# A change to a kernel

A Trainium2 kernel in raw Bass. Each change is traced through the code before it is run; then its result is given, and at the end why.

## The inputs

From the reference program:

~~~python
D_MODEL = 1024
BATCH = 1
SEQ = 256
DEPTH = 1
HEAD_DIM = 64
ROT_DIM = HEAD_DIM // 4
ROPE_THETA = 500000.0
N_HEADS_A = 8
MOBA_BLOCK = 256
MOBA_TOPK = 3
MOBA_CHUNK = 64
DIL_PAIRS = ((128, 1), (512, 4), (2048, 16))
HEADS_PER_GROUP_B = 4
N_HEADS_B = HEADS_PER_GROUP_B * len(DIL_PAIRS)
WIDTH_A = N_HEADS_A * HEAD_DIM
WIDTH_B = N_HEADS_B * HEAD_DIM
WIDTH_B_OUT = HEADS_PER_GROUP_B * HEAD_DIM
IN_COLS = 3 * WIDTH_A + 3 * WIDTH_B + 2 * D_MODEL
N_EXPERTS = 32
TOP_K = 4
D_FF = D_MODEL
SWIGLU_LIMIT = 7.0
SWIGLU_ALPHA = 1.702
EXPERT_BLOCK = 128
NORM_EPS = 1e-5
kernel_name = "moba_dilated_gated_moe_hybrid"
_drawn_inputs = setup_inputs
def setup_inputs(seed: int = 0) -> dict:
    key = jax.random.key(seed)
    ks = jax.random.split(key, 20)
    f32 = jnp.float32
    nrm = lambda k, shape, s: jax.random.normal(k, shape, f32) * s
    L, D, E, F = DEPTH, D_MODEL, N_EXPERTS, D_FF
    return {
        "x": nrm(ks[0], (BATCH, SEQ, D), 1.0),
        "ln_mix_g": 1.0 + nrm(ks[1], (L, D), 0.02),
        "w_in": nrm(ks[2], (L, D, IN_COLS), D ** -0.5),
        "b_gate_a": nrm(ks[3], (L, D), 0.02),
        "b_gate_b": nrm(ks[4], (L, D), 0.02),
        "w_o_a": nrm(ks[5], (L, WIDTH_A, D), WIDTH_A ** -0.5),
        "w_o_b": nrm(ks[6], (L, WIDTH_B_OUT, D), WIDTH_B_OUT ** -0.5),
        "w_out": nrm(ks[7], (L, D, D), D ** -0.5),
        "ln_ffn_g": 1.0 + nrm(ks[8], (L, D), 0.02),
        "w_router": nrm(ks[9], (L, D, E), D ** -0.5),
        "b_router": nrm(ks[10], (L, E), 0.01),
        "w_gate": nrm(ks[11], (L, E, D, F), D ** -0.5),
        "b_gate": nrm(ks[12], (L, E, F), 0.01),
        "w_up": nrm(ks[13], (L, E, D, F), D ** -0.5),
        "b_up": nrm(ks[14], (L, E, F), 0.01),
        "w_down": nrm(ks[15], (L, E, F, D), F ** -0.5),
        "b_down": nrm(ks[16], (L, E, D), 0.01),
        "ln_final_g": 1.0 + nrm(ks[17], (D,), 0.02),
    }
def setup_inputs(seed=0):
    import zlib
    import numpy as np
    out = dict(_drawn_inputs(seed))
    spreads = {}
    factors = {'b_gate_a': 8.0,
     'b_gate_b': 21.472,
     'b_gate': 23.994,
     'b_up': 34.946,
     'b_down': 22.798,
     'ln_final_g': 23.799,
     'ln_mix_g': 2.675,
     'b_router': 3.093}
    for name, (base, spread) in spreads.items():
        noise = np.random.default_rng([zlib.crc32(name.encode()), seed]).standard_normal(out[name].shape)
        drawn = base * np.exp(spread * noise) if base else spread * noise
        out[name] = __import__('jax').numpy.asarray(drawn.astype(out[name].dtype))
    for name, factor in factors.items():
        out[name] = (out[name] * factor).astype(out[name].dtype)
    return out
~~~

## The kernel

This version passes the check below. Parts that the changes do not touch are left out, as marked.

~~~python
from contextlib import ExitStack
import concourse.bass as bass
from concourse import mybir
P = 128
D = 1024
KT = D // P
SEQ = 256
NB = SEQ // P
HD = 64
HEADS_A = 8
HEADS_G = 4
DILATIONS = (1, 4, 16)
# ... lines 13 to 19 left out
EPS = 1e-5
E = 32
TOP_K = 4
SLOTS = 64
MAX_OVER = SEQ * TOP_K // (SLOTS + 1)
# ... lines 25 to 30 left out
FAR = 4096.0
# ... lines 32 to 39 left out
CHUNK = 512
QK_CHUNKS = {0: 0, 1: 4, 3: 8, 4: 12, 5: 16}
V_CHUNKS = {2: (0, 512), 6: (512, 512), 7: (1024, 256)}
GATE_CHUNK0 = 8
# ... lines 44 to 51 stand in the diff
def shape_constants():
    import numpy as np
    c = np.zeros((P, N_CONST), np.float32)
    row, col = np.arange(P)[:, None], np.arange(P)[None, :]
    c[:, C_ID:C_ID + P] = row == col
    c[:, C_TRI:C_TRI + P] = row < col
    c[:, C_ONE:C_ONE + P] = 1.0
# ... lines 59 to 64 stand in the diff
        ang = (np.arange(P) + P * b).astype(np.float32)[:, None] * inv.astype(np.float32)[None, :]
        cos, sin = np.cos(ang).astype(np.float32), np.sin(ang).astype(np.float32)
        c[:, C_COS + b * ROT:C_COS + (b + 1) * ROT] = np.concatenate([cos, cos], 1)
        c[:, C_SIN + b * ROT:C_SIN + (b + 1) * ROT] = np.concatenate([-sin, sin], 1)
    m = np.full((P, N_MASK), HIDE, np.float32)
    for b in range(NB):
        keys = P * (b + 1)
        back = (row + P * b) - np.arange(keys)[None, :]
# ... lines 73 to 78 left out
def layer(nc, x, ln_mix_g, w_in, b_gate_a, b_gate_b, w_o_a, w_o_b, w_out, ln_ffn_g, w_router, b_router,
# ... lines 80 to 83 left out
    def sem(name):
        return ctx.enter_context(nc.semaphore(name))
    with ctx:
        wg_at = nc.sbuf_base + (-nc.sbuf_base) % 32
        wg = sb("wg", [P, KT, D])
        wu = sb("wu", [P, KT, D])
        wd = sb("wd", [P, KT, D])
# ... lines 91 to 98 left out
        xs = sb("xs", [P, NB, D])
# ... lines 100 to 113 left out
        work = sb("work", [P, 4608])
# ... lines 115 to 124 left out
        cst = sb("cst", [P, N_CONST])
# ... lines 126 to 134 left out
        stat = sb("stat", [P, 64])
# ... lines 136 to 138 left out
        y_out, g_fin = ring[0][:, 0:NB, :], ring[8][:, 0, :]
# ... lines 140 to 145 left out
        b_dn = [y_bufs[1][0:E, 512 * h:512 * h + 512] for h in range(2)]
        x_g = o_t[:, 3:5, :].rearrange("p a t -> p (a t)").rearrange("p (k c) -> p k c", c=SLOTS)
        a_t = o_t[:, 0:2, :].rearrange("p a t -> p (a t)").rearrange("p (k c) -> p k c", c=SLOTS)
        sel_t = o_t[:, 2, :]
        sel = work[:, 0:128].rearrange("p (b c) -> p b c", c=SLOTS)
        pick_bias = nc.alloc_sbuf_tensor_at("pick_bias", [P, 2 * SLOTS], F32R, offset=work_at + 128 * 4)
        bias_hi = nc.alloc_sbuf_tensor_at("bias_hi", [P, 2, 512], F32R, offset=gates_at)
        sel_p = work[:, 1536:1792].rearrange("p (b c) -> p b c", c=2 * SLOTS)
        iota_o = work[:, 256:320]
        pick = [work[:, at:at + 128].rearrange("p (k e) -> p k e", e=E) for at in (384, 512)]
        pick_p = work[:, 640:768].rearrange("p (k e) -> p k e", e=E)
        logits = work[:, 768:832].rearrange("p (b e) -> p b e", e=E)
        chosen = work[:, 832:896].rearrange("p (b e) -> p b e", e=E)
        prob = work[:, 896:960].rearrange("p (b e) -> p b e", e=E)
        pos = work[:, 960:1024].rearrange("p (b e) -> p b e", e=E)
        prob_t = work[0:E, 1024:1280]
        tab = work[0:E, 1280:1344]
        offs = work[:, 1344:1360]
        top_v = work[:, 1400:1416]
        top_f = work[:, 1416:1424]
        top_e = work[:, 1424:1432]
        top_i = sb("top_i", [P, NB, 8], U32)
        over_i = sb("over_i", [1, 20], I32)
        ps = ctx.enter_context(nc.psum_tensor("ps", [P, 8, 512], F32))
        G, U, X, DN, Y = 0, 1, 2, 3, 4
        PROJ = ((0, 1), (4, 5))
        MIX = (0, 1, 6, 7)
        ident = cst[:, C_ID:C_ID + P]
# ... lines 174 to 179 stand in the diff
        ld_first = [sem(f"ld_first{q}") for q in range(PARTS)]
        ld_chunk = [sem(f"ld_chunk{s}") for s in range(4)]
        ld_wo, ld_wout, ld_gfin, ld_bdn = sem("ld_wo"), sem("ld_wout"), sem("ld_gfin"), sem("ld_bdn")
        ld_ring = [sem(f"ld_ring{s}") for s in range(RING)]
# ... lines 184 to 190 stand in the diff
        x_turned, h_ready, h_lo_ready = sem("x_turned"), sem("h_ready"), sem("h_lo_ready")
        hi_ready, lo_ready = sem("hi_ready"), sem("lo_ready")
        proj_done, proj_read = sem("proj_done"), sem("proj_read")
        rot_step, rotated = sem("rot_step"), sem("rotated")
# ... lines 195 to 200 left out
        mix_step, mix_ready = sem("mix_step"), sem("mix_ready")
        res_ready = sem("res_ready")
        ld_bias, bias_hi_ready, bias_lo_ready = sem("ld_bias"), sem("bias_hi_ready"), sem("bias_lo_ready")
# ... lines 204 to 214 stand in the diff
        sel_step, g_step, u_step, selp_step = sem("sel_step"), sem("g_step"), sem("u_step"), sem("selp_step")
# ... lines 216 to 222 stand in the diff
        win_v = w_in[0].rearrange("(k p) n -> p k n", p=P)
        row_v = [t[0].rearrange("(k p) -> k p", p=P) for t in (ln_mix_g, b_gate_a, b_gate_b)]
        expert_v = [t[0].rearrange("e (j p r) f -> e j p r f", p=P, r=RUN) for t in (w_gate, w_up, w_down)]
# ... lines 226 to 252 left out
        def _(sp):
            sp.dma_start(xs[:, 0, :], x_v[0]).then_inc(ld_x[0], 16)
            def chunk(c):
                if c >= 4:
                    sp.wait_ge(proj_done, NB * (c - 3))
# ... lines 258 to 260 left out
            def piece(n, e):
                m, j = n % PIECES // 2, n % 2
                sp.dma_start(ring[n % RING][:], expert_v[m][e, j]).then_inc(ld_ring[n % RING], 16)
            sp.dma_start(cst[:], consts).then_inc(ld_cst, 16)
            for q in range(PARTS):
                sp.dma_start(slots[0][:, 2 * q:2 * q + 2, :], win_v[:, 2 * q:2 * q + 2, 0:CHUNK]).then_inc(ld_first[q], 16)
            sp.dma_start(xs[:, 1, :], x_v[1]).then_inc(ld_x[1], 16)
            for c in range(1, 4):
                chunk(c)
            for r in range(1, 3):
                sp.dma_start(rows[8 * r:8 * r + 8, :], row_v[r]).then_inc(ld_rows, 16)
            sp.dma_start(rows_f[:], ln_ffn_g[0].rearrange("(j c) -> j c", c=RUN * P)).then_inc(ld_rows, 16)
            chunk(4)
            sp.dma_start(msk, masks).then_inc(ld_msk, 16)
            for part in range(2):
                for h in range(2):
                    at = 2 * E * part + E * h
                    sp.dma_start(bias_raw[at:at + E, 0, :], b_gate[0][:, 512 * h:512 * h + 512]).then_inc(ld_bias, 16)
                    sp.dma_start(bias_raw[at:at + E, 1, :], b_up[0][:, 512 * h:512 * h + 512]).then_inc(ld_bias, 16)
            sp.dma_start(w_rt[:].rearrange("p (j r) e -> p j r e", r=RUN), w_router[0].rearrange("(j p r) e -> p j r e", p=P, r=RUN))\
              .then_inc(ld_small, 16)
            sp.dma_start(b_rt[:], b_router.broadcast_to([P, E])).then_inc(ld_small, 16)
            for c in range(5, N_CHUNKS):
                chunk(c)
            sp.wait_ge(gate_done, 8)
            sp.dma_start(woa, w_o_a[0].rearrange("(k p) n -> p k n", p=P)).then_inc(ld_wo, 16)
            sp.dma_start(wob, w_o_b[0].rearrange("(k p) n -> p k n", p=P)).then_inc(ld_wo, 16)
            for h in range(2):
                sp.wait_ge(gate_done, 12 + 4 * h)
                sp.dma_start(wo[:, 4 * h:4 * h + 4, :], w_out[0].rearrange("(k p) n -> p k n", p=P)[:, 4 * h:4 * h + 4, :])\
                  .then_inc(ld_wout, 16)
            sp.wait_ge(scored, N_UNITS)
            sp.wait_ge(row_max, n_soft[N_UNITS])
            piece(0, 0)
            sp.wait_ge(pv_done, N_UNITS // 2)
            piece(1, 0)
            sp.wait_ge(oproj_done, KT)
            for n in range(2, 6):
                piece(n, 0)
            sp.wait_ge(mix_ready, KT)
            piece(6, 1)
            for h in range(2):
                sp.wait_ge(wo_used, h + 1)
                piece(7 + h, 1)
            for h in range(2):
                sp.dma_start(b_dn[h], b_down[0][:, 512 * h:512 * h + 512]).then_inc(ld_bdn, 16)
            sp.wait_ge(logit_done, NB)
            piece(9, 1)
            for n in range(RING, E * PIECES):
                sp.wait_ge(pieces_used, n - RING + 1)
                piece(n, n // PIECES)
            sp.wait_ge(pieces_used, E * PIECES - 3)
            sp.dma_start(g_fin, ln_final_g.rearrange("(a d) -> a d", a=1).broadcast_to([P, D])).then_inc(ld_gfin, 16)
            sp.wait_ge(over_ready, 1)
            count = sp.value_load(over_i[0:1, 16:17], min_val=0, max_val=MAX_OVER)
            with sp.If(count > 0):
                with sp.Fori(0, count) as k:
                    e = sp.value_load(over_i[0:1, bass.ds(k, 1)], min_val=0, max_val=E - 1)
                    for q in range(PIECES):
                        sp.wait_ge(pieces_used, (k + E - 1) * PIECES + q + 1)
# ... lines 321 to 327 stand in the diff
        def _(pool):
            pool.memset(stat[:, 60:62], -0.5).then_inc(neg_half, 1)
            pool.wait_ge(neg_half, 1)
            for n in range(3 * NB):
                pool.wait_ge(var_ready, n + 1)
                pool.tensor_tensor(stat[:, 12 + n:13 + n], stat[:, 6 + n:7 + n], stat[:, 60:61], ALU.pow)\
                    .then_inc(rstd_ready, 1)
        @block.scalar
        def _(act):
            act.dma_start(rows[0:8, :], row_v[0]).then_inc(ld_mix, 16)
            def split_hi(c, q):
                n = V_CHUNKS[c][1] if c in V_CHUNKS else CHUNK
                act.activation(w_hi[:, c % 2, 2 * q:2 * q + 2, 0:n], slots[c % 4][:, 2 * q:2 * q + 2, 0:n], ACT.Copy)\
# ... lines 341 to 354 left out
            act.activation(work[:, 1024:2048], xs[:, 1, :], ACT.Square, accum_out=stat[:, 1:2]).then_inc(sq_act, 1)
            split_hi_chunk(1)
            qk_seen = 0
            for c in range(8):
                for b in range(NB):
                    act.wait_ge(proj_done, NB * c + b + 1)
                    if c in QK_CHUNKS:
                        if qk_seen >= 2:
                            act.wait_ge(qk_turned, qk_seen - 1)
                        act.activation(stage[b], ps[:, PROJ[c % 2][b], :], ACT.Copy).then_inc(proj_read, 1)
                        qk_seen += 1
                    else:
                        at, n = V_CHUNKS[c]
                        act.activation(v_tok[:, b, at:at + n], ps[:, PROJ[c % 2][b], 0:n], ACT.Copy).then_inc(proj_read, 1)
# ... lines 369 to 374 left out
            def exps(u):
                for n, (b, at, w, _m) in enumerate(unit_rows(u)):
                    s = n_soft[u] + n
                    act.wait_ge(row_max, s + 1)
                    act.activation(probs[u % 2][:, at:at + w], masked[u % 2][:, at:at + w], ACT.Exp,
                                   bias=stat[:, 20 + (s % 4):21 + (s % 4)], scale=SCALE,
                                   accum_out=stat[:, 24 + (s % 4):25 + (s % 4)]).then_inc(exp_done, 1)
            def evac_o(t):
                act.wait_ge(pv_done, tile_end[t] + 1)
                act.activation(o_t[:, t, :], ps[:, 6 + t % 2, 0:SEQ], ACT.Copy).then_inc(o_ready, 1)
            act.wait_ge(ld_bias, 16 * 8)
            act.activation(bias_hi[2 * E:P], bias_raw[2 * E:P], ACT.Copy).then_inc(bias_hi_ready, 1)
            act.activation(bias_tab[0:2 * E], bias_raw[0:2 * E], ACT.Copy).then_inc(bias_hi_ready, 1)
            act.wait_ge(cols_ready, 2)
            act.wait_ge(bias_lo_ready, 1)
# ... lines 390 to 403 left out
            def split_o(t0, t1):
                act.wait_ge(o_ready, t1)
                act.activation(o_hi[:, t0:t1, :], o_t[:, t0:t1, :], ACT.Copy).then_inc(o_hi_ready, 1)
# ... lines 407 to 409 left out
            split_hi(N_CHUNKS + 1, 1)
            evac_o(5)
            split_o(5, 6)
# ... lines 413 to 418 stand in the diff
                               bias=stat[:, 30 + b:31 + b], accum_out=stat[:, 32 + b:33 + b]).then_inc(rt_exp, 1)
            def item_sigmoid(n):
                act.wait_ge(g_ready, n + 1)
                act.activation(sig, g_act, ACT.Sigmoid, scale=ALPHA).then_inc(sig_done, 1)
            def turned_selection(pairs, bank=DN):
                act.wait_ge(sel_turned, pairs)
                act.activation(sel_t, ps[:, bank, 0:SEQ], ACT.Copy).then_inc(sel_t_ready, 1)
            def gathered_out(n):
                act.wait_ge(gathered, n + 1)
                act.activation(x_rows, ps[:, X, :], ACT.Copy).then_inc(x_rows_ready, 1)
            def turned_activation(n):
                act.wait_ge(a_turned, n + 1)
                act.activation(a_t.rearrange("p (h j) c -> p j h c", h=2),
                               ps[:, G, :].rearrange("p (j h c) -> p j h c", h=2, c=SLOTS), ACT.Copy)\
                   .then_inc(a_t_ready, 1)
            def item_out(n, side, y_pair):
                act.wait_ge(pieces_used, n * PIECES + 6)
                for h in range(2):
                    act.activation(y_pair[SLOTS * side:SLOTS * side + SLOTS, 512 * h:512 * h + 512],
                                   ps[SLOTS * h:SLOTS * h + SLOTS, DN, :], ACT.Copy).then_inc(y_ready, 1)
            def pair(i, first=False, last=False):
                for side in range(2):
# ... lines 441 to 446 left out
                    if last and side:
                        turned_selection(E // 2, bank=X)
# ... lines 449 to 451 left out
            act.wait_ge(prob_turned, 1)
            act.activation(prob_t, ps[0:E, DN, 0:SEQ], ACT.Copy).then_inc(prob_t_ready, 1)
# ... lines 454 to 458 left out
            count = act.value_load(over_i[0:1, 16:17], min_val=0, max_val=MAX_OVER)
            with act.If(count > 0):
                with act.Fori(0, count) as k:
                    n = k + E
                    gathered_out(n)
                    item_sigmoid(n)
# ... lines 465 to 476 stand in the diff
                n = in_ap.shape[0]
                return pe.transpose(out_ap, in_ap, ident[0:n, 0:n])
            pe.wait_ge(ld_cst, 16)
# ... lines 480 to 498 left out
            def lo_by_hi(c, b, bank, n, last=False):
                pe.wait_ge(h_lo_ready, 2 * (b + 1))
                for k in range(KT):
                    mm = pe.matmul(ps[:, bank, 0:n], h_lo[:, b, k, :], w_hi[:, c % 2, k, 0:n],
                                   start=False, stop=(last and k == KT - 1))
# ... lines 504 to 587 left out
            def weigh_values(q):
# ... lines 589 to 592 left out
                for n in range(len(unit_blocks(2 * q))):
                    for u in (2 * q, 2 * q + 1):
                        (b, at, kb, v, first, last) = unit_blocks(u)[n]
                        half = unit_out(u)[1]
                        mm = pe.matmul(ps[HD * half:HD * half + HD, 6 + t % 2, P * b:P * b + P],
                                       v_tok[:, kb, v:v + HD], p_t[u % 2][:, at:at + P], start=first, stop=last,
                                       skip_group_check=True)
# ... lines 600 to 628 left out
            for m in range(KT):
# ... lines 630 to 636 left out
                mixer_product(m, range(4, 6), slice(SEQ, 2 * SEQ)).then_inc(oproj_done, 1)
            pe.wait_ge(ld_wout, 32)
            def out_product(b, h, ks=range(KT)):
                for k in ks:
                    if b == 0 and h == 0:
                        pe.wait_ge(mix_ready, k + 1)
                    mm = pe.matmul(ps[:, 2 + 2 * b + h, :], mix_t[:, k, P * b:P * b + P],
                                   wo[:, k, 512 * h:512 * h + 512], start=(k == 0), stop=(k == KT - 1))
                    if (b, h) == (1, 1) and k % 4 == 3:
                        mm.then_inc(wo_used, 1)
                if k == KT - 1 and (b, h) != (1, 1):
                    mm.then_inc(wout_done, 1)
            def turn_residual(b, h):
                pe.wait_ge(res_ready, 2 * b + h + 1)
                if b == 1:
                    pe.wait_ge(h_ready, 4 + h + 1)
                for k in range(4):
                    mm = turn(ps[:, 6 + h, P * k:P * k + P], every_fourth(xs[:, b, 512 * h:512 * h + 512], k))
                mm.then_inc(x_turned, 1)
            def logits_of(b, ks=range(KT)):
                for k in ks:
                    if k % 4 == 0:
                        pe.wait_ge(h_ready, 4 + 2 * b + k // 4 + 1)
                    mm = pe.matmul(ps[:, b, 0:E], h_t[:, k, P * b:P * b + P], w_rt[:, k, :],
                                   start=(k == 0), stop=(k == KT - 1))
                if k == KT - 1:
                    mm.then_inc(logit_done, 1)
            low, high = range(0, 4), range(4, KT)
            for b in range(NB):
                for h in range(2):
                    out_product(b, h, low)
# ... lines 668 to 701 stand in the diff
                return mm
            def turn_gathered(n):
                pe.wait_ge(x_rows_ready, n + 1)
                turn_rows(X, x_rows).then_inc(xg_turned, 1)
            def turn_activation(n):
                pe.wait_ge(act_ready, n + 1)
                turn_rows(G, a_rows).then_inc(a_turned, 1)
            def product(m, e, bank, lhs, bias=True, again=None):
                if bias:
                    if m == 0:
                        pe.wait_ge(pick_ready, e + 1)
                    pe.matmul(ps[:, bank, :], pick_bias[:], bias_tab[:, m, :], start=True, stop=False, skip_group_check=True)
                    if m == 0:
                        pe.wait_ge(xg_ready, e + 1)
                for j in range(2):
                    n = (E if again is not None else e) * PIECES + 2 * m + j
                    pe.wait_ge(ld_ring[n % RING], (n // RING + 1 if again is None else again + (n // RING + 1)) * 16)
                    for r in range(RUN):
                        k = RUN * j + r
                        for h in range(2):
                            mm = pe.matmul(ps[SLOTS * h:SLOTS * h + SLOTS, bank, :], lhs[:, k, :],
                                           ring[n % RING][:, r, 512 * h:512 * h + 512],
                                           start=(k == 0 and not bias), stop=(k == KT - 1), skip_group_check=True)
                    mm.then_inc(pieces_used, 1)
            def down(n, again=None):
                product(2, n, DN, a_t, bias=False, again=again)
            def turn_selection(pairs, outputs, bank=DN):
                if bank == DN:
# ... lines 730 to 734 left out
            def combine(pairs, slots, y_pair, bs=range(NB)):
                pe.wait_ge(sel_t_ready, pairs)
                for b in bs:
                    for h in range(2):
                        mm = pe.matmul(ps[:, Y + 2 * b + h, :], sel_t[0:slots, P * b:P * b + P],
# ... lines 740 to 746 stand in the diff
            mm.then_inc(prob_turned, 1)
            turn_gathered(0)
            pe.wait_ge(nov_ready, 1)
            pe.wait_ge(prob_t_ready, 1)
            pe.matmul(ps[0:E, DN, 0:1], tri[0:E, 0:E], tab[:, 32:33], start=True, stop=True).then_inc(ostart_done, 1)
            def pair(i, first=False, last=False):
                for side in range(2):
                    n = i * 2 + side
                    product(0, n, G, x_g)
                    if not (last and side):
                        gather(n + 1)
                    if side == 0 and not first:
                        turn_selection(i, i * 4)
                    product(1, n, U, x_g)
                    if side == 0 and first:
                        pe.wait_ge(tab_ready, 1)
                        pe.matmul(ps[:, DN, 0:33], ones[0:E, :], tab[:, 0:33], start=True, stop=True).then_inc(tab_done, 1)
# ... lines 764 to 767 left out
                    if last and side:
                        turn_selection(E // 2, 2 * E, bank=X)
                    turn_activation(n)
                    if side == 0 and first:
                        pe.wait_ge(over_ready, 1)
                    elif side == 1:
                        pe.wait_ge(y_ready, i * 4 + 2)
# ... lines 775 to 785 stand in the diff
            pair(E // 2 - 1, last=True)
            pe.wait_ge(y_ready, 2 * E)
            combine(E // 2, P, y_bufs[(E // 2 - 1) % 2])
            count = pe.value_load(over_i[0:1, 16:17], min_val=0, max_val=MAX_OVER)
            with pe.If(count > 0):
                with pe.Fori(0, count) as k:
                    n = k + E
                    gather(n)
                    turn_gathered(n)
                    product(0, n, G, x_g, again=k)
                    product(1, n, U, x_g, again=k)
# ... lines 797 to 800 left out
                    combine(k + (E // 2 + 1), SLOTS, y_bufs[0])
        @block.vector
        def _(dve):
            def variance(n):
                dve.tensor_scalar(stat[:, 6 + n:7 + n], stat[:, n:n + 1], 1.0 / D, EPS, ALU.mult, ALU.add)\
                   .then_inc(var_ready, 1)
            def normalise(n, b):
                dve.wait_ge(rstd_ready, n + 1)
                dve.tensor_scalar(xn[:, b, :], xs[:, b, :], stat[:, 12 + n:13 + n], None, ALU.mult)\
                   .then_inc(xn_ready, 1)
            dve.wait_ge(ld_x[0], 16)
            dve.tensor_tensor_reduce(work[:, 0:1024], xs[:, 0, :], xs[:, 0, :], 1.0, 0.0, ALU.mult, ALU.add,
                                     stat[:, 0:1]).then_inc(sq_done, 1)
# ... lines 814 to 821 left out
            def input_out(b):
                for h in range(2):
                    dve.wait_ge(x_turned, 2 * b + h + 1)
                    dve.tensor_tensor(h_hi[:, b, 4 * h:4 * h + 4, :],
                                      ps[:, 2 + 2 * b + h, :].rearrange("p (k t) -> p k t", t=P),
                                      spread(cols[:, 4 * h:4 * h + 4], (4, P)), ALU.mult).then_inc(h_ready, 1)
                for h in range(2):
                    dve.wait_ge(h_ready, 2 * b + h + 1)
                    for k in range(4 * h, 4 * h + 4):
                        ins = dve.scalar_tensor_tensor(h_lo[:, b, k, :], ps[:, 2 + 2 * b + h, P * (k % 4):P * (k % 4) + P],
# ... lines 832 to 840 left out
            dve.wait_ge(sq_act, 1)
# ... lines 842 to 858 left out
            for c in range(8):
# ... lines 860 to 866 left out
                if c in QK_CHUNKS:
                    for b in range(NB):
# ... lines 869 to 876 left out
                        dve.tensor_tensor(ra, s[:, :, 0:ROT], cos.broadcast_to([P, 8, ROT]), ALU.mult).then_inc(rot_step, 1)
# ... lines 878 to 883 left out
                        dve.tensor_tensor(s[:, :, 0:ROT], ra, rb, ALU.add).then_inc(rotated, 1)
# ... lines 885 to 890 left out
            def row_maxima(u):
# ... lines 892 to 897 left out
                for n, (b, at, w, mk) in enumerate(unit_rows(u)):
                    s = n_soft[u] + n
                    dve.tensor_tensor_reduce(masked[u % 2][:, at:at + w], flat[:, at:at + w], msk[:, mk:mk + w],
                                             1.0, HIDE, ALU.add, ALU.max, stat[:, 28 + n:29 + n]).then_inc(soft_step, 1)
# ... lines 902 to 907 left out
            def divide(u):
                nonlocal soft_steps
                for n, (b, at, w, _m) in enumerate(unit_rows(u)):
                    s = n_soft[u] + n
                    dve.wait_ge(exp_done, s + 1)
                    dve.reciprocal(stat[:, 34 + (s % 4):35 + (s % 4)], stat[:, 24 + (s % 4):25 + (s % 4)]).then_inc(soft_step, 1)
# ... lines 914 to 916 left out
                    dve.tensor_scalar(pr, pr, stat[:, 34 + (s % 4):35 + (s % 4)], None, ALU.mult).then_inc(probs_ready, 1)
# ... lines 918 to 925 left out
            dve.wait_ge(bias_hi_ready, 1)
            dve.tensor_tensor(bias_tab[2 * E:P], bias_raw[2 * E:P], bias_hi[2 * E:P], ALU.subtract).then_inc(bias_lo_ready, 1)
# ... lines 928 to 944 left out
            for m in range(KT):
                dve.wait_ge(gates_ready, 1 if m < 2 else 2)
                dve.wait_ge(oproj_done, m + 1)
                ta, tb = work[:, 512 * (m % 2):512 * (m % 2) + 256], work[:, 512 * (m % 2) + 256:512 * (m % 2) + 512]
                dve.tensor_tensor(ta, ps[:, MIX[m % 4], 0:SEQ], gates[:, 0, m, :], ALU.mult).then_inc(mix_step, 1)
                dve.tensor_tensor(tb, ps[:, MIX[m % 4], SEQ:2 * SEQ], gates[:, 1, m, :], ALU.mult).then_inc(mix_step, 1)
                dve.wait_ge(mix_step, 2 * m + 2)
                dve.tensor_tensor(mix_t[:, m, :], ta, tb, ALU.add).then_inc(mix_ready, 1)
            dve.wait_ge(mix_ready, KT)
            rt = 0
            def step(ins):
                nonlocal rt
                rt += 1
                ins.then_inc(rt_step, 1)
                dve.wait_ge(rt_step, rt)
            def residual(b, h):
                q = slice(512 * h, 512 * h + 512)
                if (b, h) == (1, 1):
                    dve.wait_ge(wo_used, 2)
                else:
# ... lines 965 to 978 stand in the diff
                                  ps[:, 6 + h, :].rearrange("p (k t) -> p k t", t=P),
                                  spread(cols[:, 24 + 4 * h:24 + 4 * h + 4], (4, P)), ALU.mult).then_inc(h_ready, 1)
            def choose(b):
                dve.wait_ge(logit_done, b + 1)
                dve.wait_ge(rstd_ready, NB + b + 1)
                lg, tv = logits[:, b, :], top_v[:, 8 * b:8 * b + 8]
                step(dve.scalar_tensor_tensor(lg, ps[:, b, 0:E], stat[:, 14 + b:15 + b], b_rt[:], ALU.mult, ALU.add))
                step(dve.max(tv, lg))
                dve.tensor_scalar(stat[:, 30 + b:31 + b], tv[:, 0:1], -1.0, None, ALU.mult).then_inc(rt_exp_in, 1)
                step(dve.max_index(top_i[:, b, :], tv, lg))
                step(dve.tensor_copy(top_f[:, 4 * b:4 * b + 4], top_i[:, b, 0:4]))
                step(dve.tensor_tensor(pick[b], iota[:, 0:E].rearrange("p (a e) -> p a e", a=1).broadcast_to([P, TOP_K, E]),
                                       spread(top_f[:, 4 * b:4 * b + 4], (TOP_K, E)), ALU.is_equal))
                dve.tensor_reduce(chosen[:, b, :], pick[b].rearrange("p k e -> p e k"), AX.X, ALU.add).then_inc(chosen_ready, 1)
            def weigh(b):
                dve.wait_ge(rt_exp, b + 1)
                step(dve.reciprocal(stat[:, 40 + b:41 + b], stat[:, 32 + b:33 + b]))
                step(dve.tensor_scalar(top_e[:, 4 * b:4 * b + 4], top_e[:, 4 * b:4 * b + 4], stat[:, 40 + b:41 + b], None, ALU.mult))
                if b:
# ... lines 998 to 1027 stand in the diff
            def at_expert(tab_ap, e):
# ... lines 1029 to 1035 stand in the diff
                dve.tensor_tensor(half, slot_ids, at_expert(pos, e), ALU.is_equal).then_inc(selp_step, 1)
                dve.wait_ge(selp_step, steps)
                return dve.tensor_tensor(half, half, at_expert(prob, e), ALU.mult)
            def select_pair(i):
# ... lines 1040 to 1042 left out
            def gathered_out(n):
                dve.wait_ge(xg_turned, n + 1)
                dve.tensor_tensor(x_g.rearrange("p (h j) c -> p j h c", h=2),
                                  ps[:, X, :].rearrange("p (j h c) -> p j h c", h=2, c=SLOTS),
                                  gain, ALU.mult).then_inc(xg_ready, 1)
            def gate_part(n):
                dve.wait_ge(pieces_used, n * PIECES + 2)
                dve.tensor_scalar(g_act, ps[:, G, :], LIMIT, None, ALU.min).then_inc(g_ready, 1)
                dve.wait_ge(sig_done, n + 1)
                dve.tensor_tensor(g_act, g_act, sig, ALU.mult).then_inc(g_step, 1)
            def up_part(n):
                dve.wait_ge(pieces_used, n * PIECES + 4)
                dve.tensor_scalar(u_act, ps[:, U, :], LIMIT, -LIMIT, ALU.min, ALU.max).then_inc(u_step, 1)
# ... lines 1056 to 1066 stand in the diff
            dve.tensor_reduce(tab[:, 32:33], tab[:, 33:36], AX.X, ALU.add).then_inc(nov_ready, 1)
            dve.wait_ge(nov_ready, 1)
            gathered_out(0)
            dve.wait_ge(ostart_done, 1)
            step(dve.tensor_scalar(tab[:, 36:52], iota[0:E, 0:16], ps[0:E, DN, 0:1], None, ALU.subtract))
            step(dve.tensor_scalar(tab[:, 0:16], tab[:, 36:52], tab[:, 32:33], None, ALU.is_lt))
            step(dve.tensor_scalar(tab[:, 16:32], tab[:, 36:52], 0.0, None, ALU.is_ge))
            step(dve.tensor_tensor(tab[:, 16:32], tab[:, 0:16], tab[:, 16:32], ALU.mult))
            step(dve.tensor_scalar(tab[:, 36:52], tab[:, 36:52], 1.0, float(SLOTS), ALU.add, ALU.mult))
            step(dve.tensor_tensor(tab[:, 0:16], tab[:, 36:52], tab[:, 16:32], ALU.mult))
            dve.tensor_scalar(tab[:, 16:32], tab[:, 16:32], cst[0:E, C_EID:C_EID + 1], None, ALU.mult).then_inc(tab_ready, 1)
            def overflow_out():
                dve.wait_ge(tab_done, 1)
                step(dve.tensor_copy(offs, ps[:, DN, 0:16]))
                dve.tensor_copy(over_i[0:1, 0:17], ps[0:1, DN, 16:33]).then_inc(over_ready, 1)
            def pair(i, first=False, last=False):
                for side in range(2):
                    n = i * 2 + side
                    if not (last and side):
                        select(n + 1, n + 1)
# ... lines 1087 to 1103 left out
            count = dve.value_load(over_i[0:1, 16:17], min_val=0, max_val=MAX_OVER)
            with dve.If(count > 0):
                with dve.Fori(0, count) as k:
# ... lines 1107 to 1109 left out
                    dve.tensor_tensor(iota_o, iota, offs[:, bass.ds(k, 1)].broadcast_to([P, SLOTS]), ALU.add)\
                       .then_inc(fin_step, 1)
                    dve.wait_ge(fin_step, k + 1)
                    ids = iota_o.rearrange("p (a c) -> p a c", a=1).broadcast_to([P, NB, SLOTS])
                    pick_biases(e)
                    select(n, e, ids)
                    select_p(n + 1, 0, e, ids).then_inc(selp_ready, 1)
# ... lines 1117 to 1139 stand in the diff
    import numpy as _np
    import concourse.bacc as _bacc
    from concourse import mybir as _mybir
    from concourse.bass_utils import run_bass_kernel_spmd as _run
# ... lines 1144 to 1150 left out
    out = nc.dram_tensor("out_dram", (1, SEQ, D), _mybir.dt.float32, kind="ExternalOutput").ap()
# ... lines 1152 to 1154 left out
~~~

## The check

Each version is built for the chip and then run in the instruction-level simulator with its race detector on. The run must end, and the outputs must be finite and agree with the reference within bounds. A version can fail by a data race, a semaphore race, a deadlock, NaN or inf, wrong values, a read of memory that it has not written, or a refusal by the build. The simulator fills memory that was never written with NaN and refuses most reads of bytes that still belong to an earlier tile.

## Change 1, to the kernel above

~~~diff
--- before.py
+++ after.py
@@ -44,8 +44,8 @@
 N_CHUNKS = 12
 CHUNK_COL = [0, 512, 1024, 1536, 2048, 2560, 3072, 3584, 3840, 4352, 4864, 5376]
 QA, KA, QB, KB = 0, 4, 8, 14
-C_ID, C_TRI, C_ONE, C_IOTA, C_EID, C_COS, C_SIN, C_PAIR = 0, 128, 256, 384, 448, 449, 481, 513
-N_CONST = 577
+C_ID, C_TRI, C_ONE, C_IOTA, C_EID, C_COS, C_SIN, C_PAIR, C_FAR, C_IOTF = 0, 128, 256, 384, 448, 449, 481, 513, 577, 705
+N_CONST = 769
 MASK_A = [(0, 128), (128, 256)]
 MASK_B = [(384, 384), (768, 768)]
 N_MASK = 1536
@@ -59,6 +59,8 @@
     c[:, C_IOTA:C_IOTA + 64] = np.arange(64)
     c[:, C_EID] = np.arange(P)
     c[:, C_PAIR:C_PAIR + 64] = row % 64 == np.arange(64)[None, :]
+    c[:, C_FAR:C_FAR + P] = c[:, C_TRI:C_TRI + P] + FAR * c[:, C_ID:C_ID + P]
+    c[:, C_IOTF:C_IOTF + 64] = np.arange(64) + FAR
     half = ROT // 2
     inv = np.float32(500000.0) ** (-np.arange(half, dtype=np.float32) / np.float32(half))
     for b in range(NB):
@@ -174,6 +176,7 @@
         tri = cst[:, C_TRI:C_TRI + P]
         ones = cst[:, C_ONE:C_ONE + P]
         iota = cst[:, C_IOTA:C_IOTA + 64]
+        tri_far, iota_far = cst[:, C_FAR:C_FAR + P], cst[:, C_IOTF:C_IOTF + 64]
         pairs_id = cst[:, C_PAIR:C_PAIR + 64].rearrange("p (h e) -> p h e", e=E)
         ld_x = [sem(f"ld_x{b}") for b in range(NB)]
         ld_mix, ld_cst, ld_msk, ld_rows, ld_small = sem("ld_mix"), sem("ld_cst"), sem("ld_msk"), sem("ld_rows"), sem("ld_small")
@@ -184,7 +187,7 @@
         wo_used = sem("wo_used")
         o_hi_ready, o_lo_ready = sem("o_hi_ready"), sem("o_lo_ready")
         oproj_done, wout_done = sem("oproj_done"), sem("wout_done")
-        sq_act = sem("sq_act")
+        sq_act, sq_res, sq_fin = sem("sq_act"), sem("sq_res"), sem("sq_fin")
         sq_done, var_ready, rstd_ready, xn_ready = sem("sq_done"), sem("var_ready"), sem("rstd_ready"), sem("xn_ready")
         neg_half = sem("neg_half")
         rows_turned, cols_ready = sem("rows_turned"), sem("cols_ready")
@@ -204,11 +207,12 @@
         logit_done, rt_step = sem("logit_done"), sem("rt_step")
         rt_exp_in, rt_exp = sem("rt_exp_in"), sem("rt_exp")
         chosen_ready, prob_ready = sem("chosen_ready"), sem("prob_ready")
-        pos_done, prob_turned, prob_t_ready = sem("pos_done"), sem("prob_turned"), sem("prob_t_ready")
+        pos0_done, pos_done, prob_turned, prob_t_ready = sem("pos0_done"), sem("pos_done"), sem("prob_turned"), sem("prob_t_ready")
         count_done, nov_ready, ostart_done, tab_ready, tab_done, over_ready = (
             sem("count_done"), sem("nov_ready"), sem("ostart_done"), sem("tab_ready"), sem("tab_done"), sem("over_ready"))
         pieces_used = sem("pieces_used")
         pick_ready = sem("pick_ready")
+        first_sel = sem("first_sel")
         sel_ready, gathered, x_rows_ready = sem("sel_ready"), sem("gathered"), sem("x_rows_ready")
         xg_turned, xg_ready = sem("xg_turned"), sem("xg_ready")
         g_ready, sig_done, act_ready = sem("g_ready"), sem("sig_done"), sem("act_ready")
@@ -216,7 +220,7 @@
         a_turned, a_t_ready, y_ready = sem("a_turned"), sem("a_t_ready"), sem("y_ready")
         selp_ready, sel_turned, sel_t_ready = sem("selp_ready"), sem("sel_turned"), sem("sel_t_ready")
         combined = sem("combined")
-        fin_sum = sem("fin_sum")
+        y_gained, fin_act = sem("y_gained"), sem("fin_act")
         fin_step, fin_ready, stored = sem("fin_step"), sem("fin_ready"), sem("stored")
         x_v = x[0].rearrange("(b p) d -> b p d", p=P)
         out_v = out[0].rearrange("(b p) d -> b p d", p=P)
@@ -321,7 +325,10 @@
                         piece(E * PIECES + q, e)
             for b in range(NB):
                 for h in range(2):
-                    sp.wait_ge(fin_ready, 2 * b + h + 1)
+                    if (b, h) == (1, 1):
+                        sp.wait_ge(fin_act, 1)
+                    else:
+                        sp.wait_ge(fin_ready, 2 * b + h + 1)
                     sp.dma_start(out_v[b][:, 512 * h:512 * h + 512], y_out[:, b, 512 * h:512 * h + 512]).then_inc(stored, 16)
             sp.wait_ge(stored, 32 * NB)
         @block.gpsimd
@@ -413,6 +420,13 @@
             act.wait_ge(gate_read, 16)
             for v in (gates[:, :, 0:2, :], gates[:, :, 2:KT, :]):
                 act.activation(v, v, ACT.Sigmoid).then_inc(gates_ready, 1)
+            for n in range(2 * NB):
+                b, h = divmod(n, 2)
+                act.wait_ge(res_ready, n + 1)
+                if n:
+                    act.wait_ge(sq_res, n)
+                act.activation(work[:, 1024:1536], xs[:, b, 512 * h:512 * h + 512], ACT.Square, scale=D ** -0.5,
+                               accum_out=stat[:, 44 + n:45 + n]).then_inc(sq_res, 1)
             for b in range(NB):
                 act.wait_ge(rt_exp_in, b + 1)
                 act.activation(top_e[:, 4 * b:4 * b + 4], top_v[:, 8 * b:8 * b + 4], ACT.Exp,
@@ -465,12 +479,13 @@
                     turned_activation(n)
                     item_out(n, 0, y_bufs[0])
                     turned_selection(k + (E // 2 + 1))
-            for b in range(NB):
-                for h in range(2):
-                    n = 2 * b + h
-                    act.wait_ge(res_ready, 4 + n + 1)
-                    act.activation(work[:, 512 * n:512 * n + 512], xs[:, b, 512 * h:512 * h + 512], ACT.Square,
-                                   accum_out=stat[:, 50 + n:51 + n]).then_inc(sq_act, 1)
+            for n in range(2 * NB):
+                act.wait_ge(combined, (count + E // 2) * 4 - (2 * NB - 1 - n))
+                act.activation(work[:, 512 * n:512 * n + 512], ps[:, Y + n, :], ACT.Square, scale=D ** -0.5,
+                               accum_out=stat[:, 50 + n:51 + n]).then_inc(sq_fin, 1)
+            act.wait_ge(rstd_ready, 3 * NB)
+            act.wait_ge(y_gained, 2 * NB)
+            act.activation(y_out[:, 1, 512:1024], xs[:, 1, 512:1024], ACT.Copy, scale=stat[:, 17:18]).then_inc(fin_act, 1)
         @block.tensor
         def _(pe):
             def turn(out_ap, in_ap):
@@ -668,34 +683,44 @@
             out_product(0, 0, high)
             out_product(0, 1, high)
             out_product(1, 0, high)
-            pe.wait_ge(ld_small, 16 * 2)
-            pe.wait_ge(bias_hi_ready, 2)
-            pe.wait_ge(bias_lo_ready, 1)
             turn_residual(0, 0)
             turn_residual(0, 1)
             out_product(1, 1, range(4, 6))
             turn_residual(1, 0)
+            pe.wait_ge(ld_small, 16 * 2)
+            pe.wait_ge(bias_hi_ready, 2)
+            pe.wait_ge(bias_lo_ready, 1)
+            logits_of(0)
             out_product(1, 1, range(6, KT))
-            logits_of(0, range(0, 4))
+            logits_of(1, range(0, 4))
             turn_residual(1, 1)
-            logits_of(0, range(4, KT))
-            logits_of(1)
             pe.wait_ge(chosen_ready, 1)
-            pe.matmul(ps[:, X, 0:E], tri, chosen[:, 0, :], start=True, stop=True)
-            pe.matmul(ps[:, X, E:2 * E], ones, chosen[:, 0, :], start=True, stop=False)
+            pe.matmul(ps[:, DN, 0:E], tri_far, chosen[:, 0, :], start=True, stop=True).then_inc(pos0_done, 1)
+            logits_of(1, range(4, KT))
+            def gather_block(b):
+                for h in range(2):
+                    mm = pe.matmul(ps[SLOTS * h:SLOTS * h + SLOTS, X, :], sel[:, b, :],
+                                   xs[:, b, 512 * h:512 * h + 512], start=(b == 0), stop=(b == NB - 1),
+                                   skip_group_check=True)
+                if b == NB - 1:
+                    mm.then_inc(gathered, 1)
+            def gather(n):
+                pe.wait_ge(sel_ready, n)
+                for b in range(NB):
+                    gather_block(b)
+            def residual_in(b):
+                for h in range(2):
+                    pe.matmul(ps[:, Y + 2 * b + h, :], ident, xs[:, b, 512 * h:512 * h + 512], start=True, stop=False,
+                              skip_group_check=True)
+            pe.matmul(ps[:, G, E:2 * E], ones, chosen[:, 0, :], start=True, stop=False)
+            pe.wait_ge(first_sel, 1)
+            gather_block(0)
+            residual_in(0)
             pe.wait_ge(chosen_ready, 2)
-            pe.matmul(ps[:, X, E:2 * E], tri, chosen[:, 1, :], start=False, stop=True).then_inc(pos_done, 1)
+            pe.matmul(ps[:, G, E:2 * E], tri_far, chosen[:, 1, :], start=False, stop=True).then_inc(pos_done, 1)
             for b in range(NB):
-                mm = pe.matmul(ps[0:E, G, 0:1], chosen[:, b, :], ones[:, 0:1], start=(b == 0), stop=(b == NB - 1))
+                mm = pe.matmul(ps[0:E, U, 0:1], chosen[:, b, :], ones[:, 0:1], start=(b == 0), stop=(b == NB - 1))
             mm.then_inc(count_done, 1)
-            def gather(n):
-                pe.wait_ge(sel_ready, n + 1)
-                for b in range(NB):
-                    for h in range(2):
-                        mm = pe.matmul(ps[SLOTS * h:SLOTS * h + SLOTS, X, :], sel[:, b, :],
-                                       xs[:, b, 512 * h:512 * h + 512], start=(b == 0), stop=(b == NB - 1),
-                                       skip_group_check=True)
-                mm.then_inc(gathered, 1)
             def turn_rows(bank, rows_ap):
                 for j in range(4):
                     mm = turn(ps[:, bank, P * j:P * j + P], every_fourth(rows_ap, j))
@@ -740,7 +765,8 @@
                                        y_pair[0:slots, 512 * h:512 * h + 512], start=False, stop=False,
                                        skip_group_check=True)
                         mm.then_inc(combined, 1)
-            gather(0)
+            pe.wait_ge(first_sel, 2)
+            gather_block(1)
             pe.wait_ge(prob_ready, 2)
             for b in range(NB):
                 mm = turn(ps[0:E, DN, P * b:P * b + P], prob[:, b, :])
@@ -775,11 +801,12 @@
                     pe.wait_ge(a_t_ready, n + 1)
                     down(n)
                     if side == 0 and first:
+                        residual_in(1)
                         pe.wait_ge(ld_bdn, 32)
                         for b in range(NB):
                             for h in range(2):
                                 pe.matmul(ps[:, Y + 2 * b + h, :], prob_t[:, P * b:P * b + P],
-                                          b_dn[h], start=True, stop=False, skip_group_check=True)
+                                          b_dn[h], start=False, stop=False, skip_group_check=True)
             pair(0, first=True)
             for i in range(1, E // 2 - 1):
                 pair(i)
@@ -965,14 +992,10 @@
                     dve.wait_ge(wout_done, 2 * b + h + 1)
                 dve.tensor_tensor(xs[:, b, q], xs[:, b, q], ps[:, 2 + 2 * b + h, :], ALU.add).then_inc(res_ready, 1)
                 dve.wait_ge(res_ready, 2 * b + h + 1)
-            def squares(b, h):
-                q = slice(512 * h, 512 * h + 512)
-                step(dve.tensor_tensor_reduce(work[:, 1536 + 512 * h:2048 + 512 * h], xs[:, b, q], xs[:, b, q], 1.0, 0.0,
-                                              ALU.mult, ALU.add, stat[:, 44 + 2 * b + h:45 + 2 * b + h]))
             def residual_norm(b):
-                step(dve.tensor_tensor(stat[:, 2 + b:3 + b], stat[:, 44 + 2 * b:45 + 2 * b],
-                                       stat[:, 45 + 2 * b:46 + 2 * b], ALU.add))
-                variance(NB + b)
+                dve.wait_ge(sq_res, 2 * b + 2)
+                dve.tensor_scalar(stat[:, 8 + b:9 + b], stat[:, 44 + 2 * b:45 + 2 * b], stat[:, 45 + 2 * b:46 + 2 * b], EPS,
+                                  ALU.add, ALU.add).then_inc(var_ready, 1)
             def turned_residual(b, h):
                 dve.wait_ge(x_turned, 4 + 2 * b + h + 1)
                 dve.tensor_tensor(h_t[:, 4 * h:4 * h + 4, P * b:P * b + P],
@@ -998,30 +1021,31 @@
                     dve.wait_ge(prob_ready, b)
                 step(dve.tensor_tensor(pick_p, pick[b], spread(top_e[:, 4 * b:4 * b + 4], (TOP_K, E)), ALU.mult))
                 dve.tensor_reduce(prob[:, b, :], pick_p.rearrange("p k e -> p e k"), AX.X, ALU.add).then_inc(prob_ready, 1)
+            def select_first(b, pos_ap):
+                dve.tensor_scalar(sel[:, b, :], iota_far, pos_ap[:, 0:1], stat[:, 14 + b:15 + b], ALU.is_equal, ALU.mult)\
+                   .then_inc(first_sel, 1)
             residual(0, 0)
-            squares(0, 0)
             residual(0, 1)
-            squares(0, 1)
             residual_norm(0)
             residual(1, 0)
             turned_residual(0, 0)
             turned_residual(0, 1)
-            squares(1, 0)
             turned_residual(1, 0)
+            choose(0)
             residual(1, 1)
-            squares(1, 1)
             turned_residual(1, 1)
+            dve.wait_ge(pos0_done, 1)
+            step(dve.tensor_scalar(pos[:, 0, :], ps[:, DN, 0:E], -FAR, None, ALU.add))
+            select_first(0, ps[:, DN, :])
             residual_norm(1)
-            choose(0)
             choose(1)
+            dve.wait_ge(pos_done, 1)
+            select_first(1, ps[:, G, E:2 * E])
+            step(dve.tensor_scalar(pos[:, 1, :], ps[:, G, E:2 * E], -FAR, None, ALU.add))
             def pick_biases(e):
                 dve.tensor_copy(pick_bias[:].rearrange("p (h c) -> p h c", c=SLOTS),
                                 pairs_id[:, :, bass.ds(e, 1)].broadcast_to([P, 2, SLOTS])).then_inc(pick_ready, 1)
-            dve.wait_ge(chosen_ready, 2)
-            step(dve.tensor_scalar(pos, chosen, FAR, -FAR, ALU.mult, ALU.add))
             pick_biases(0)
-            dve.wait_ge(pos_done, 1)
-            step(dve.tensor_tensor(pos, pos, ps[:, X, 0:2 * E].rearrange("p (b e) -> p b e", e=E), ALU.add))
             gain = cols[:, 24:32].rearrange("p (h j a) -> p j h a", h=2, a=1).broadcast_to([P, 4, 2, SLOTS])
             rstd_b = stat[:, 14:16].rearrange("p (b a) -> p b a", a=1).broadcast_to([P, NB, SLOTS])
             iota_b = iota.rearrange("p (a c) -> p a c", a=1).broadcast_to([P, NB, SLOTS])
@@ -1029,7 +1053,7 @@
                 return tab_ap[:, :, bass.ds(e, 1)].broadcast_to([P, NB, SLOTS])
             def select(n, e, slot_ids=iota_b):
                 dve.tensor_tensor(sel, slot_ids, at_expert(pos, e), ALU.is_equal).then_inc(sel_step, 1)
-                dve.wait_ge(sel_step, n + 1)
+                dve.wait_ge(sel_step, n)
                 dve.tensor_tensor(sel, sel, rstd_b, ALU.mult).then_inc(sel_ready, 1)
             def select_p(steps, side, e, slot_ids=iota_b):
                 half = sel_p[:, :, SLOTS * side:SLOTS * side + SLOTS]
@@ -1056,11 +1080,10 @@
                 dve.wait_ge(u_step, n + 1)
                 dve.wait_ge(g_step, n + 1)
                 dve.scalar_tensor_tensor(a_rows, u_act, 1.0, g_act, ALU.add, ALU.mult).then_inc(act_ready, 1)
-            select(0, 0)
             weigh(0)
             weigh(1)
             dve.wait_ge(count_done, 1)
-            cnt = ps[0:E, G, 0:1]
+            cnt = ps[0:E, U, 0:1]
             step(dve.tensor_scalar(tab[:, 33:34], cnt, float(SLOTS), None, ALU.is_gt))
             step(dve.tensor_scalar(tab[:, 34:35], cnt, float(2 * SLOTS), None, ALU.is_gt))
             step(dve.tensor_scalar(tab[:, 35:36], cnt, float(3 * SLOTS), None, ALU.is_gt))
@@ -1117,23 +1140,30 @@
                     gathered_out(n)
                     gate_part(n)
                     up_part(n)
-            for n in range(2 * NB):
+            dve.wait_ge(ld_gfin, 16)
+            def gained(n):
                 b, h = divmod(n, 2)
-                half = xs[:, b, 512 * h:512 * h + 512]
-                dve.wait_ge(combined, (count + E // 2) * 4 - (2 * NB - 1 - n))
-                dve.tensor_tensor(half, half, ps[:, Y + n, :], ALU.add).then_inc(res_ready, 1)
-            dve.wait_ge(ld_gfin, 16)
-            for b in range(NB):
-                dve.wait_ge(sq_act, 1 + 2 * (b + 1))
-                dve.tensor_tensor(stat[:, 4 + b:5 + b], stat[:, 50 + 2 * b:51 + 2 * b], stat[:, 51 + 2 * b:52 + 2 * b], ALU.add)\
-                   .then_inc(fin_sum, 1)
-                dve.wait_ge(fin_sum, b + 1)
-                variance(2 * NB + b)
+                q = slice(512 * h, 512 * h + 512)
+                dve.wait_ge(sq_fin, n + 1)
+                dve.tensor_tensor(xs[:, b, q], ps[:, Y + n, :], g_fin[:, q], ALU.mult).then_inc(y_gained, 1)
+            def final_norm(b):
+                dve.wait_ge(sq_fin, 2 * b + 2)
+                dve.tensor_scalar(stat[:, 10 + b:11 + b], stat[:, 50 + 2 * b:51 + 2 * b], stat[:, 51 + 2 * b:52 + 2 * b], EPS,
+                                  ALU.add, ALU.add).then_inc(var_ready, 1)
+            def scaled(b, h):
+                q = slice(512 * h, 512 * h + 512)
                 dve.wait_ge(rstd_ready, 2 * NB + b + 1)
-                for h in range(2):
-                    q = slice(512 * h, 512 * h + 512)
-                    dve.scalar_tensor_tensor(y_out[:, b, q], xs[:, b, q], stat[:, 16 + b:17 + b], g_fin[:, q], ALU.mult, ALU.mult)\
-                       .then_inc(fin_ready, 1)
+                dve.wait_ge(y_gained, 2 * b + h + 1)
+                dve.tensor_scalar(y_out[:, b, q], xs[:, b, q], stat[:, 16 + b:17 + b], None, ALU.mult).then_inc(fin_ready, 1)
+            gained(0)
+            final_norm(0)
+            gained(1)
+            gained(2)
+            scaled(0, 0)
+            scaled(0, 1)
+            final_norm(1)
+            gained(3)
+            scaled(1, 0)
 _INS = ["x", "ln_mix_g", "w_in", "b_gate_a", "b_gate_b", "w_o_a", "w_o_b", "w_out", "ln_ffn_g", "w_router", "b_router",
         "w_gate", "b_gate", "w_up", "b_up", "w_down", "b_down", "ln_final_g"]
 def kernel(**inputs):
~~~

### Trace

1. The diff in order.
 - Constants: adds C_FAR (577:705) and C_IOTF (705:769), with N_CONST 769. `tri_far` and `iota_far` are views of `cst`.
 - Semaphores: adds sq_res, sq_fin, pos0_done, first_sel, y_gained and fin_act; drops fin_sum.
 - SP: the last store waits for fin_act.
 - ACT: four residual squares into `work[:, 1024:1536]` with sums in stat 44..47; final squares from banks 4..7; one output quarter.
 - PE: router order changed; position matmuls in banks DN=3 and G=0; counts in U=1; the first gather split; the residual added through banks 4..7.
 - DVE: `squares` removed, `residual_norm` rewritten, `select_first` added, choose(0) moved before residual(1, 1), and a new tail.

2. Constants. 577+128=705 and 705+64=769, so the ranges are disjoint. `C_TRI + FAR * C_ID` puts 4096 on the diagonal. For a chosen token the matmul gives 4096 + rank; for one not chosen it gives the rank alone. `iota_far` is 4096 + slot, so equality holds only for a chosen token whose rank equals the slot. Adding -FAR afterwards gives the former `pos`: the rank if chosen, rank-4096 if not. For block 1, `ones` times chosen[0] adds block 0's count. The values are small integers, exact in fp32. The formula closes.

3. PE and DVE waits. PE's `turn_residual(1, 0)` needs res_ready 3 and h_ready 5; DVE supplies both before it waits for x_turned 7. `logits_of(0)` needs h_ready 6, which is set before choose(0). choose(0) waits logit_done 1 and rstd_ready 3. residual(1, 1) waits wo_used 2, which comes from `out_product(1, 1, range(6, KT))`, issued after logits_of(0). PE's turn_residual(1, 1) then needs res_ready 4 and h_ready 6. The pos0 matmul needs chosen_ready 1, and logits_of(1, 4..7) needs h_ready 8. DVE reaches both before waiting for pos0_done. No cycle appears in these lines.

4. Banks. Does pos0 in bank 3 meet residual(0, 1)'s read? `chosen_ready` 1 is incremented after DVE waited for res_ready 2, so no. `ones` into bank 0 follows chosen_ready 1, hence the logits read. The later `start=False` adds in columns E:2E, whose bits that first matmul set, and no other start touches bank 0 between them. Counts in bank 1 follow chosen_ready 2, after the second logits read. `residual_in(0)` starts banks 4 and 5 after first_sel 1, and DVE increments that after its waits for res_ready 3 and 4. Banks 6 and 7 start in pair(0), long after the turned residual reads. The bias product then uses `start=False` and adds to the residual. These close.

5. Residual statistics. `scale=D ** -0.5` is 1/32, so squares sum to x²/D. `residual_norm(0)` waits sq_res 2 and writes stat 8; `residual_norm(1)` waits sq_res 4 and writes stat 9. Pool maps stat 6+n to 12+n, so these give stat 14 and 15. The numbering closes.

6. The scratch of those squares: is anything live in `work[:, 1024:1536]`? The views inside that range include prob_t (1024:1280), tab (1280:1344), offs (1344:1360), `top_v = work[:, 1400:1416]`, top_f (1416:1424) and top_e (1424:1432). The removed DVE squares used columns 1536 and up, clear of all of these. The new ACT write covers top_v.

7. Timing of n=2. ACT's gates are `act.wait_ge(res_ready, 3)` and `act.wait_ge(sq_res, 2)`. DVE increments res_ready to 3 in residual(1, 0), then runs turned_residual(0, 0), (0, 1), (1, 0) and choose(0). There `step(dve.max(tv, lg))` writes top_v[:, 0:8], columns 1400:1408. Does anything make it wait for ACT's square 2? The only DVE wait on sq_res so far is residual_norm(0), at 2, met by squares 0 and 1. rstd_ready 3 descends from that same value. logit_done 1 descends from h_ready 6, ld_small and the bias waits; the ACT increments among these precede the squares. x_turned 7 comes from PE turns gated by DVE semaphores. None implies sq_res 3. In the other direction, ACT's res_ready 3 comes before `dve.max`. So ACT's write of 1400:1408 and DVE's write of the same bytes, with the following reads in max_index and the negation, have no order. The same holds for top_f, written by `tensor_copy` in choose(0). The engines are independent queues and need a semaphore here; none is present. This is a data race.

8. Timing of n=3. Does it do harm even with a lucky schedule? ACT waits res_ready 4, which DVE issues in residual(1, 1), after choose(0). The square then overwrites top_v of block 0. Only afterwards does ACT compute `act.activation(top_e[...], top_v[:, 8 * b:8 * b + 4], ACT.Exp, bias=stat[:, 30 + b...])`. It would exponentiate squares divided by 1024 instead of logits, and block 0's expert weights would be wrong and finite. Block 1 is spared: choose(1) follows residual_norm(1), which waits sq_res 4.

9. The tail. ACT's final waits run 61, 62, 63, 64 for count 0, matching 4 increments per pair over 16 pairs. Each `gained(n)` reads bank 4+n after sq_fin n+1, so the two readers never share a bank. It overwrites xs only after PE's last gather, which is older than the combine in PE's in-order completion. final_norm(b) needs sq_fin 2b+2 and fills stat 10+b; Pool returns stat 16+b. `scaled(0, 1)` needs y_gained 2, already issued. ACT's quarter needs y_gained 4 and rstd_ready 6, and uses stat 17. SP stores it after fin_act 1. The tail closes.

10. First gather: first_sel 1 precedes `gather_block(0)` and first_sel 2 precedes `gather_block(1)`. Later `gather(n)` waits sel_ready n and `select(n)` waits sel_step n, consistent with select(0) having gone.

11. Ranking. The missing order in step 7 lies in the waits themselves, on every schedule, and is reached at choose(0). The overwrite in step 8 is certain too, but it occurs later. With the race detector on, the unordered write to `work[:, 1400:1408]` by ACT's square and DVE's max should be reported first. Without the detector, wrong values for the first 128 tokens would follow.

Verdict before the run: it fails with a data race (chance of passing: 3 in 100).

### Result

The version failed with a data race.

~~~text
RaceCondition: Single-core race (core 0)
WRITE(work) without proper synchronization with prior op WRITE(work) which is Activation instruction #127, but this WRITE is only synchronized with Activation instructions through #126.
Prior Instruction I-836 : ACT Activation wait:S[sq_res]>=2 out=[dt.float32@work_set+1024:[[4608, 128], [1, 512]], dt.float32@stat_set+46:[[64, 128], [1, 1]]] in=[dt.float32@xs_set+1024:[[2048, 128], [1, 512]], 0, 0.03125, 0] func=ActivationFunctionType.Square  update:S[sq_res]++1
Current Instruction I-6015 : DVE Max wait:S[rt_step]>=1 out=[dt.float32@work_set+1400:[[4608, 128], [1, 8]]] in=[dt.float32@work_set+768:[[4608, 128], [1, 32]]]  update:S[rt_step]++1
~~~

## Trying a fix

Step 7 found it. Prior I-836, the ACT square of n=2 (sq_res>=2, accumulator stat+46), writes work+1024 for 512 columns; current I-6015, DVE max in choose(0), writes work+1400. DVE is synchronized through Activation #126, one short of #127. Step 8's overwrite has the same root.

~~~diff
--- before.py
+++ after.py
@@ -426,5 +426,5 @@
                 if n:
                     act.wait_ge(sq_res, n)
-                act.activation(work[:, 1024:1536], xs[:, b, 512 * h:512 * h + 512], ACT.Square, scale=D ** -0.5,
+                act.activation(work[:, 1536:2048], xs[:, b, 512 * h:512 * h + 512], ACT.Square, scale=D ** -0.5,
                                accum_out=stat[:, 44 + n:45 + n]).then_inc(sq_res, 1)
             for b in range(NB):
~~~

Columns 1536:2048 miss every router table, and the removed DVE squares used them at this stage. res_ready 1 orders ACT behind DVE's earlier work. sel_p at 1536:1792 is written after residual_norm(1) has waited for sq_res 4. The risks are a left-out view in those columns, and a second race or a wrong value in the split gather or new tail, which the first stop hid. Passing looks likely. Chance of passing: 85 in 100.

The patched version passed the check.

The run confirms that moving the scratch clears the race and that the outputs agree; the patched version was not run on a chip. The patch cures the fault, adds no wait and gives up no part of the change. Columns 1536:1792 are now shared with `sel_p`, which relies on `residual_norm(1)`'s `sq_res` wait. Waiting for `sq_res` 4 before `choose(0)` would not do: square 3 needs `res_ready` 4, incremented after it.

## Why change 1 failed

Where two engines touch the same bytes and at least one of them writes, a semaphore path must order the two accesses. The code and the message rest on this rule, and the Trainium skill's architecture page adds that engines run in parallel and synchronize only through semaphores. Before the change, DVE wrote the squares itself, in its own queue, from column 1536 up, clear of the top views.

A chip would be harmed too: block 0's Exp follows square 3 on ACT's FIFO queue and would read squares in place of logits. The chip was not run.

The trace in hindsight. Step 7 decided it: it named the square, the DVE instruction, the columns and the missing `sq_res` 3. Step 8's second fault, block 0's `top_v` overwritten before its Exp, follows from the code but was not run to an output; the patched version lacks it, since its squares no longer touch 1400:1432. That version keeps the new constants, the reordered router, the split gather and the tail, so its pass bears out steps 2 to 5, 9 and 10 for the simulator only.

To carry over. When a computation moves to another engine and its discarded output gets a new scratch range, intersect that range with every named view of the buffer, and for each overlap look for a semaphore path covering each trip of the loop, not only the first ones. Then check that no ordered write replaces a value that is still to be read, since square 3 was ordered after `choose(0)` and would still have destroyed block 0's `top_v`.
